# A change to a kernel

A Trainium2 kernel in raw Bass. Each change is traced through the code before it is run; then its result is given, and at the end why.

## The inputs

From the reference program:

~~~python
D_MODEL = 1024
BATCH = 1
SEQ = 256
DEPTH = 2
HEAD_DIM = 64
ROT_DIM = HEAD_DIM // 4
ROPE_THETA = 500000.0
NORM_EPS = 1e-6
NEG_INF = -1e30
MOBA_HEADS = 8
MOBA_BLOCK = 256
MOBA_TOPK = 3
MOBA_Q_CHUNK = 32
NSA_HEADS = 8
NSA_KV_HEADS = 2
NSA_GROUP = NSA_HEADS // NSA_KV_HEADS
NSA_CMP_LEN = 32
NSA_CMP_STRIDE = 16
NSA_CMP_HIDDEN = 256
NSA_SEL_BLOCK = 64
NSA_SEL_TOPK = 16
NSA_WINDOW = 512
NSA_Q_CHUNK = 32
NSA_FORCE = 1e4
DIFF_HEADS = 8
DIFF_QK_DIM = HEAD_DIM
DIFF_V_DIM = 2 * HEAD_DIM
DIFF_Q_CHUNK = 128
FFN_HIDDEN = -(-8 * D_MODEL // (3 * 256)) * 256
MOBA_W = MOBA_HEADS * HEAD_DIM
NSA_Q_W = NSA_HEADS * HEAD_DIM
NSA_KV_W = 3 * 2 * NSA_KV_HEADS * HEAD_DIM
NSA_GATE_W = 3 * NSA_HEADS
SPARSE_IN = 3 * MOBA_W + NSA_Q_W + NSA_KV_W + NSA_GATE_W
SPARSE_SPLITS = [MOBA_W, 2 * MOBA_W, 3 * MOBA_W, 3 * MOBA_W + NSA_Q_W, 3 * MOBA_W + NSA_Q_W + NSA_KV_W]
SPARSE_OUT = MOBA_W + NSA_Q_W
DIFF_OUT = DIFF_HEADS * DIFF_V_DIM
DEPTH_2 = 1
GRID_W = 64
EPS = 1e-6
def setup_inputs(seed=0):
    out = dict(first_inputs(seed))
    for name, value in second_inputs(seed + 1).items():
        if name != "x":
            out[name + "_2"] = value
    return out
def setup_inputs(seed=0):
    import zlib
    import numpy as np
    out = dict(_drawn_inputs(seed))
    spreads = {}
    factors = {'attn_norm': 3.66,
     'moba_q_norm': 8.0,
     'moba_k_norm': 8.0,
     'nsa_q_norm': 8.0,
     'nsa_k_norm': 8.0,
     'nsa_cmp_pos': 6.029,
     'diff_q_norm': 7.973,
     'diff_k_norm': 8.0,
     'diff_out_norm': 4.986,
     'ctx_2': 2.796,
     'c_ctx_2': 4.506,
     'ada_b_2': 3.192,
     'norm_g_2': 5.607,
     'dn_norm_g_2': 8.0,
     'final_g_2': 2.799}
    for name, (base, spread) in spreads.items():
        noise = np.random.default_rng([zlib.crc32(name.encode()), seed]).standard_normal(out[name].shape)
        drawn = base * np.exp(spread * noise) if base else spread * noise
        out[name] = jnp.asarray(drawn.astype(out[name].dtype))
    for name, factor in factors.items():
        out[name] = (out[name] * factor).astype(out[name].dtype)
    return out
~~~

## The kernel

This version passes the check below. Parts that the changes do not touch are left out, as marked.

~~~python
import math
from contextlib import ExitStack
import concourse.bass as bass
import numpy as np
from concourse import mybir
ALU = mybir.AluOpType
ACT = mybir.ActivationFunctionType
AX = mybir.AxisListType
F32 = mybir.dt.float32
F32R = mybir.dt.float32r
I32 = mybir.dt.int32
U32 = mybir.dt.uint32
P = 128
D = 1024
KT = D // P
S = 256
TT = S // P
EPS = 1e-6
NEG = -1e30
CW = 512
WIDE = CW // 2
AW = 2 * D
HEAD = 64
# ... lines 24 to 28 left out
FFN_CHUNKS = FFN // P
# ... lines 30 to 35 left out
DN_HEADS = 8
DN_CONV = 5
ROW = 64
NKEYS = 128
TOPK = 16
PHEADS = 8
EARLY = 64
SC = 384
class Stage:
    def __init__(self, nc, name):
        self.nc, self.name, self.stack, self.sems = nc, name, ExitStack(), []
# ... lines 47 to 50 left out
        for sem in self.sems:
# ... lines 52 to 55 left out
    def sb(self, name, shape, dtype=F32):
        return self.stack.enter_context(self.nc.sbuf_tensor(f"{self.name}_{name}", shape, dtype))
    def ps(self, name, shape):
        return self.stack.enter_context(self.nc.psum_tensor(f"{self.name}_{name}", shape, F32))
    def sem(self, name):
        self.sems.append(self.nc.alloc_semaphore(f"{self.name}_{name}"))
        return self.sems[-1]
# ... lines 63 to 67 left out
class InOrder:
    def __init__(self, engine, done):
        self.engine, self.done, self.n = engine, done, 0
# ... lines 71 to 73 left out
        self.engine.wait_ge(self.done, self.n)
class Counted:
    def __init__(self, engine, done):
        self.engine, self.done, self.n = engine, done, 0
    def at(self, instruction):
        instruction.then_inc(self.done, 1)
        self.n += 1
        return self.n
    def wait(self, n):
        if n:
            self.engine.wait_ge(self.done, n)
def row_chunk(weights, chunk):
    n, c = divmod(chunk, KT)
# ... lines 87 to 97 stand in the diff
        for n in self.starts:
            for _, row, columns in self.vectors:
                if n * AW < columns:
                    yield row[:, n * AW:(n + 1) * AW], self.bias[n * AW:(n + 1) * AW]
    def zero(self, pool):
        for part, _ in self.parts():
            pool.memset(part, 0.0).then_inc(self.zeroed, 1)
    def load_bias(self, sp):
        for n, (part, bias) in enumerate(self.parts()):
            sp.wait_ge(self.zeroed, n + 1)
            sp.dma_start(part[0:1, :], bias.unsqueeze(0)).then_inc(self.bias_loaded, 16)
    def load(self, sp, chunk):
# ... lines 110 to 120 stand in the diff
        if c == 0:
            dve.wait_ge(self.bias_loaded, 16 * len(list(self.parts())))
        for silu_c, row, columns in self.vectors:
            if n * AW >= columns:
                continue
            acc = row[:, n * AW:(n + 1) * AW]
            last = dve.scalar_tensor_tensor(acc, w, silu_c[:, c:c + 1], acc, ALU.mult, ALU.add)
        last.then_inc(self.folded, 1)
class Sums:
    def __init__(self, nc, k, st, row, jobs, banks):
        self.k, self.row, self.jobs, self.banks = k, row, jobs, banks
        self.psum = st.ps("sum_psum", [P, banks, CW])
        self.summed, self.moved = (st.sem(n) for n in ("summed", "sum_moved"))
    def sum(self, pe):
        for n, j in enumerate(self.jobs):
            if n >= self.banks:
                pe.wait_ge(self.moved, n - self.banks + 1)
            pe.matmul(self.psum[:, n % self.banks, :], self.k["ones"][:], self.row[:, j * CW:(j + 1) * CW], start=True,
                      stop=True).then_inc(self.summed, 1)
    def move(self, act):
        for n, j in enumerate(self.jobs):
            act.wait_ge(self.summed, n + 1)
            act.copy(self.row[:, j * CW:(j + 1) * CW], self.psum[:, n % self.banks, :]).then_inc(self.moved, 1)
class Feed:
    def __init__(self, st, name, sources, slots):
        self.sources, self.slots, self.ring = sources, slots, len(slots)
        self.loaded = [st.sem(f"{name}_loaded{i}") for i in range(self.ring)]
    def slot(self, j):
        return self.slots[j % self.ring]
    def load(self, sp, j):
        to = self.slot(j)[:, 0:self.sources[j].shape[-1]]
        sp.dma_start(to, self.sources[j]).then_inc(self.loaded[j % self.ring], 16)
# ... lines 153 to 155 left out
    def wait(self, engine, j):
        engine.wait_ge(self.loaded[j % self.ring], 16 * (j // self.ring + 1))
def ring_slots(st, name, columns, ring=3):
    w = st.sb(name, [P, ring, columns])
    return [w[:, i, :] for i in range(ring)]
PIECES = 4
# ... lines 162 to 171 left out
        "silu_c": pst.sb("silu_c", [P, 3, KT]),
        "x": pst.sb("x", [P, TT, D]),
    })
def opening(nc, k, ins, weights, gains, bias_row, feed):
    with Stage(nc, "open") as st:
# ... lines 177 to 182 left out
        ring = 4
# ... lines 184 to 187 left out
        vectors = st.ps("vectors", [P, 4, CW])
        psum = st.ps("psum", [P, 4, CW])
        slot_loaded = [st.sem(f"slot_loaded{i}") for i in range(ring)]
        pos_loaded, x_loaded, c_loaded, gains_loaded, b_loaded, filled, freq_set, reduced, tables, dve_done = (
            st.sem(n) for n in ("pos_loaded", "x_loaded", "c_loaded", "gains_loaded", "b_loaded", "filled",
                                "freq_set", "reduced", "tables", "dve_done"))
        c_ready, product, summed, squared, mean_ready, root_ready, h_ready, turned, hi_ready, copied = (
# ... lines 195 to 198 left out
        silu_c = k["silu_c"][:, 0, :]
# ... lines 200 to 208 left out
        def _(sp):
            def chunk(c):
# ... lines 211 to 330 left out
                dve.tensor_tensor(target(k["h_lo"], n), turned_tile(n), target(k["h_hi"], n).bitcast(F32),
                                  ALU.subtract).then_inc(copied, 1)
# ... lines 333 to 357 left out
                act.copy(target(k["h_hi"], n), turned_tile(n)).then_inc(hi_ready, 1)
def normed(nc, k, name, x, g, shift, scale, out_t=None, row=None, loads=(), feeds=()):
    with Stage(nc, name) as st:
# ... lines 361 to 364 left out
        squared, mean_ready, root_ready, h_ready, turned, copied, dve_done, hi_ready, extra = (
            st.sem(n) for n in ("squared", "mean_ready", "root_ready", "h_ready", "turned", "copied", "dve_done",
                                "hi_ready", "extra"))
        sums = Sums(nc, k, st, row[0], [row[1] + n for n in (2, 3, 0, 1)], 4) if row else None
# ... lines 369 to 391 left out
                act.copy(target(k["h_hi"] if out_t is None else out_t, n), turned_tile(n)).then_inc(hi_ready, 1)
# ... lines 393 to 403 left out
        def _(dve):
# ... lines 405 to 407 left out
                dve.tensor_tensor(target(k["h_lo"], n), turned_tile(n), target(k["h_hi"], n).bitcast(F32),
                                  ALU.subtract).then_inc(copied, 1)
# ... lines 410 to 412 left out
            def scaled_gain():
                if sums is None:
                    return done.at(dve.scalar_tensor_tensor(gs[:], scale, 1.0, g, ALU.add, ALU.mult))
                for half in range(2):
                    cols = slice(half * CW, (half + 1) * CW)
                    dve.wait_ge(sums.summed, half + 1)
                    at = done.at(dve.scalar_tensor_tensor(gs[:, cols], sums.psum[:, half, :], 1.0, g[:, cols], ALU.add,
# ... lines 420 to 450 left out
def turn(nc, k, name, z, blocks, out_t, transfers=()):
    with Stage(nc, name) as st:
        banks = 6
        psum = st.ps("psum", [P, banks, CW])
        turned, copied = st.sem("turned"), st.sem("copied")
        moved = st.sem("moved")
        pairs = [blocks[i:i + 2] for i in range(0, len(blocks), 2)]
# ... lines 458 to 489 left out
def project(nc, k, name, h_t, chunks, feed, residual=None, out=None, ada=None, row=None, loads=()):
    with Stage(nc, name) as st:
        beside = Modulation(nc, k, st, *ada) if ada else None
        sums = Sums(nc, k, st, row[0], row[1], 2) if row else None
        extra = st.sem("extra")
        halves = list(range(ada[2], ada[3])) if ada else []
        ring = feed.ring
        h_hi, h_lo = k["h_hi"], k["h_lo"]
        w_hi, w_lo = (st.sb(n, [P, 2, KT * WIDE], F32R) for n in ("w_hi", "w_lo"))
        tmp = st.sb("tmp", [P, 2, WIDE])
        psum = st.ps("psum", [P, 4, CW])
        h_hi_ready, h_split, w_hi_ready, w_split, product, taken, scaled, moved = (st.sem(n) for n in (
            "h_hi_ready", "h_split", "w_hi_ready", "w_split", "product", "taken", "scaled", "moved"))
        jobs = [(j, t) for j in range(len(chunks)) for t in range(TT)]
# ... lines 504 to 510 left out
        def low_w(engine, j):
            for p, cols in enumerate(parts(j)):
                engine.wait_ge(w_hi_ready, p + 1 if j == 0 else PIECES + j)
                engine.tensor_tensor(w_lo[:, j % 2, cols], feed.slot(j)[:, cols], w_hi[:, j % 2, cols].bitcast(F32),
                                     ALU.subtract).then_inc(w_split, 1)
                if j == 0 and h_t is not None:
                    low_h(engine, p)
# ... lines 518 to 590 left out
            def high_w(j):
                feed.wait(act, j)
                if j >= 2:
                    act.wait_ge(product, TT * (j - 1))
                for p, cols in enumerate(parts(j)):
                    act.copy(w_hi[:, j % 2, cols], feed.slot(j)[:, cols]).then_inc(w_hi_ready, 1)
                    if j == 0 and h_t is not None:
                        act.copy(h_hi[:, 2 * p:2 * p + 2, :], h_t[:, 2 * p:2 * p + 2, :]).then_inc(h_hi_ready, 1)
# ... lines 599 to 610 left out
        beside = Modulation(nc, k, st, *ada)
        folds = list(range(ada[2], ada[3]))
        ring = feed.ring
# ... lines 614 to 618 left out
        ends, at = {}, -1
# ... lines 620 to 624 left out
        h_hi, h_lo = k["h_hi"], k["h_lo"]
        w_hi, w_lo = (st.sb(n, [P, 2, KT * WIDE], F32R) for n in ("w_hi", "w_lo"))
        sq = st.sb("sq", [P, TT, most * HEAD])
# ... lines 628 to 630 left out
        banks = 8
        psum = st.ps("psum", [P, banks, CW])
        w_hi_ready, w_split, product, taken, moved, placed = (st.sem(n) for n in (
            "w_hi_ready", "w_split", "product", "taken", "moved", "placed"))
        gains_loaded, squared, summed, mean_ready, root_ready, factor_ready, rotated = (st.sem(n) for n in (
            "gains_loaded", "squared", "summed", "mean_ready", "root_ready", "factor_ready", "rotated"))
        jobs = [(j, t) for j in range(len(chunks)) for t in range(TT)]
# ... lines 638 to 683 left out
            def low_w(j):
                for p, cols in enumerate(parts(j)):
                    dve.wait_ge(w_hi_ready, p + 1 if j == 0 else PIECES + j)
                    dve.tensor_tensor(w_lo[:, j % 2, cols], feed.slot(j)[:, cols], w_hi[:, j % 2, cols].bitcast(F32),
                                      ALU.subtract).then_inc(w_split, 1)
# ... lines 689 to 743 left out
            def high_w(j):
                feed.wait(act, j)
                if j >= 2:
                    act.wait_ge(product, TT * (j - 1))
                for cols in parts(j):
                    act.copy(w_hi[:, j % 2, cols], feed.slot(j)[:, cols]).then_inc(w_hi_ready, 1)
# ... lines 750 to 791 left out
        beside = Modulation(nc, k, st, *ada)
# ... lines 793 to 882 left out
            def fold(first, last):
                for n in range(first, last):
                    beside.fold(dve, halves[n])
# ... lines 886 to 931 left out
    pairs = []
# ... lines 933 to 939 left out
        ring = 3
# ... lines 941 to 944 left out
        ps = st.ps("ps", [P, 2, 2, CW])
        pp = st.ps("pp", [P, 2, CW])
        po = st.ps("po", [P, 2, CW])
        scored, masked, neg_max, exped, probs, turned, pt_ready, attended, stored, dve_done = (
            st.sem(n) for n in ("scored", "masked", "neg_max", "exped", "probs", "turned", "pt_ready",
                                "attended", "stored", "dve_done"))
# ... lines 951 to 1066 left out
    h_hi, h_lo = h_split
    ring = 3
# ... lines 1069 to 1078 left out
        py = st.ps("py", [P, TT * 2, CW])
# ... lines 1080 to 1086 left out
        x, gate = u[:], v[:, 0, :]
# ... lines 1088 to 1216 left out
def chunked(source, width, first=0):
    return [(source[j], first + j * WIDE, WIDE) for j in range(width // WIDE)]
def fed(st, chunks, slots=None):
    return Feed(st, "in", [source for source, _, _ in chunks], slots or ring_slots(st, "w", KT * WIDE))
# ... lines 1221 to 1231 left out
                h_t = sb.sb("h_t", [P, KT, S])
# ... lines 1233 to 1274 left out
def feed_forward(nc, k, ins, layer, m, g, ada, row=None, loads=(), gate_row=None):
    with Stage(nc, f"ffnw{layer}") as sf:
        columns, rows = ins[f"ffn_columns{layer}"], ins[f"ffn_rows{layer}"]
        feeds = (Feed(sf, "u", [columns[i] for i in range(FFN_CHUNKS)], ring_slots(sf, "u", 2 * D)),
                 Feed(sf, "v", [rows[i] for i in range(FFN_CHUNKS)], ring_slots(sf, "v", D)))
# ... lines 1280 to 1283 left out
    tiles, ring = FFN_CHUNKS, feed_u.ring
    h_hi, h_lo = h_split
    first = ada[2]
    chunks = ada[3] - first
    with Stage(nc, name) as st:
        sums = Sums(nc, k, st, row, (10, 11), 2) if row is not None else None
# ... lines 1290 to 1295 left out
        py = st.ps("py", [P, TT * 2, CW])
# ... lines 1297 to 1300 left out
        beside = Modulation(nc, k, st, *ada)
# ... lines 1302 to 1438 left out
def head_norm(nc, k, name, o, gain, factor, gate=None, row=None, feeds=()):
    with Stage(nc, name) as st:
        sq = st.sb("sq", [P, TT, D])
        ss = st.sb("ss", [P, TT, HEADS])
        g = st.sb("g", [P, P])
        loaded, gated, mean_ready, root_ready, dve_done = (
            st.sem(n) for n in ("loaded", "gated", "mean_ready", "root_ready", "dve_done"))
        made = Sums(nc, k, st, row[0], row[1], 2) if row else None
# ... lines 1447 to 1487 left out
    h_hi, h_lo = k["h_hi"], k["h_lo"]
# ... lines 1489 to 1493 left out
        half = st.sb("half", [P, TT])
        ring = 3
# ... lines 1496 to 1502 left out
        w_hi, w_lo = (st.sb(n, [P, 2, D], F32R) for n in ("w_hi", "w_lo"))
        tmp = st.sb("tmp", [P, 2, CW])
        ps = st.ps("ps", [P, 2, CW])
# ... lines 1506 to 1516 left out
        w_loaded = [st.sem(f"w_loaded{i}") for i in range(ring)]
# ... lines 1518 to 1607 left out
            def low_w(h):
                pool.wait_ge(w_hi_ready, h + 1)
                pool.tensor_tensor(w_lo[:, h % 2, :], w[:, h % ring, :], w_hi[:, h % 2, :].bitcast(F32), ALU.subtract
                                   ).then_inc(w_split, 1)
# ... lines 1612 to 1715 left out
            def high_w(h):
                act.wait_ge(w_loaded[h % ring], 16 * (h // ring + 1))
                if h >= 2:
                    act.wait_ge(multiplied, h - 1)
                act.copy(w_hi[:, h % 2, :], w[:, h % ring, :]).then_inc(w_hi_ready, 1)
# ... lines 1721 to 1731 left out
def diff_layer(nc, k, ins, mod, next_mod, modc):
    x = k["x"]
    silu = k["silu_c"]
    ada = ((ins["ada_w2"], ins["ada_b2"]), [(silu[:, 1, :], next_mod, 6 * D), (silu[:, 2, :], modc, 2 * D)])
# ... lines 1736 to 1752 left out
XC = 2 * S
DH = 2 * DN_HEADS
TILES = 2 * TT
def delta_qkv(nc, k, ins, h_t, q_t, k_t, v_t, y, feed):
    with Stage(nc, "dnqkv") as st:
        ring = feed.ring
        h_hi, h_lo = (st.sb(n, [P, KT, XC], F32R) for n in ("h_hi", "h_lo"))
        w_hi, w_lo = (st.sb(n, [P, 2, KT * P], F32R) for n in ("w_hi", "w_lo"))
        taps = st.sb("taps", [P, 3 * KT, DN_CONV])
        psum = st.ps("psum", [P, 4, CW])
        taps_loaded, h_hi_ready, h_split, w_hi_ready, w_split, product, conved, silued, dve_done = (
# ... lines 1764 to 1780 left out
        def _(pe):
            for b in range(blocks):
# ... lines 1783 to 1786 left out
                bank = psum[:, b % 4, 0:n]
                for c in range(KT):
                    if b == 0:
                        pe.wait_ge(h_split, c + 1)
# ... lines 1791 to 1794 left out
                last.then_inc(product, 1)
        @block.vector
        def _(dve):
            step = InOrder(dve, dve_done)
            for c in range(KT):
                dve.wait_ge(h_hi_ready, c + 1)
                dve.tensor_tensor(h_lo[:, c, :], h_t[:, c, :], h_hi[:, c, :].bitcast(F32), ALU.subtract
                                  ).then_inc(h_split, 1)
            dve.wait_ge(taps_loaded, 16)
            mid = DN_CONV // 2
            for b in range(blocks):
                dve.wait_ge(product, b + 1)
# ... lines 1807 to 1810 left out
                for tap in (0, 1, 3, 4):
                    s = tap - mid
                    for lo, hi, row in ((0, S, ROW), (S, XC, S)):
                        if hi > n:
                            continue
                        to = y[:, b % 2, lo:hi].rearrange("p (r w) -> p r w", w=row)[:, :, max(0, -s):row - max(0, s)]
                        of = psum[:, b % 4, lo:hi].rearrange("p (r w) -> p r w", w=row)[
# ... lines 1818 to 1823 left out
        def _(act):
            def high_w(b):
                feed.wait(act, b)
                if b >= 2:
                    act.wait_ge(product, b - 1)
                act.copy(w_hi[:, b % 2, :], feed.slot(b)).then_inc(w_hi_ready, 1)
            high_w(0)
            for c in range(KT):
                act.copy(h_hi[:, c, :], h_t[:, c, :]).then_inc(h_hi_ready, 1)
            high_w(1)
            for b in range(blocks):
                kind, h = b // KT, b % KT
                n = S if b < KT else XC
                to = q_t[:, h, :] if kind == 0 else (k_t, v_t)[kind - 1][h // 4][:, h % 4, 0:n]
                if b + 2 < blocks:
# ... lines 1839 to 1858 stand in the diff
        len_q = st.sb("len_q", [P, TT, DH])
# ... lines 1860 to 1897 stand in the diff
                    at = t * DN_HEADS + h
# ... lines 1899 to 1904 stand in the diff
                    at = t * DH + d * DN_HEADS
                    pe.matmul(pg[:, at:at + DN_HEADS], k["incl"][:, d, :], a[:, t, d * DN_HEADS:(d + 1) * DN_HEADS],
# ... lines 1907 to 1920 stand in the diff
                           ACT.Copy, scale=0.0).then_inc(zeroed, 1)
            act.wait_ge(loaded, 48)
            act.activation(la[:], la[:], ACT.Exp).then_inc(exp_abs, 1)
# ... lines 1924 to 1937 stand in the diff
            act.wait_ge(go_ready, 3)
            act.copy(parts[:, 0:TT, 2, 0, :], to_go[:, 0:TT, 2, :]).then_inc(hi_ready, 1)
            act.activation(k_scale[:], to_go[:, :, 1, :], ACT.Exp).then_inc(exps, 1)
            act.activation(q_scale[:], to_go[:, 0:TT, 2, :], ACT.Exp).then_inc(exps, 1)
# ... lines 1942 to 1959 stand in the diff
                of = e[:, :, lo:lo + DH]
                step(dve.tensor_scalar(of, v, -1.0, None, ALU.mult))
                last = dve.tensor_tensor(of, of, v, ALU.min)
            last.then_inc(neg_abs, 1)
            step(dve.tensor_scalar(low_b[:], ba[:, :, 0:DH], 0.0, None, ALU.min))
            dve.wait_ge(exp_abs, 3)
            dve.tensor_scalar(e[:], e[:], 1.0, None, ALU.add).then_inc(one_plus, 1)
# ... lines 1967 to 1974 stand in the diff
                                     ALU.mult).then_inc(g_ready, 1)
            dve.wait_ge(norm_logged, 2)
            step(dve.tensor_tensor(low_b[:], low_b[:], e[:, :, 0:DH], ALU.subtract))
            for d in range(2):
                heads = slice(d * DN_HEADS, (d + 1) * DN_HEADS)
# ... lines 1980 to 2002 stand in the diff
    done_by = [sum(1 for j in jobs if j[0] <= u) for u in range(len(units))]
    BANKS, RING = 4, 3
    with Stage(nc, "dnmat") as st:
        dt = st.sb("dt", [P, RING, 2, 2, P])
        pick = st.sb("pick", [P, DH])
        sel = st.sb("sel", [P, DH, P], F32R)
        minus = st.sb("minus", [P, DH, P], F32R)
        eye = st.sb("eye", [P, P], F32R)
        masks = st.sb("masks", [P, 2, 2, P], F32R)
        pgram = st.ps("pgram", [P, 2, CW])
        pkq = st.ps("pkq", [P, 2, CW])
        pexp = st.ps("pexp", [P, BANKS, CW])
# ... lines 2015 to 2021 left out
        def _(pe):
# ... lines 2023 to 2039 left out
            for j, (u, d, kind) in enumerate(jobs):
# ... lines 2041 to 2046 left out
                bank = pexp[:, j % BANKS, :]
# ... lines 2048 to 2058 left out
        def _(dve):
            dve.tensor_tensor(pick[:], k["ident"][:, 0:DH], k["ident"][:, DH:2 * DH], ALU.add).then_inc(sel_made, 1)
            dve.wait_ge(sel_made, 1)
            dve.tensor_copy(sel[:], pick[:].unsqueeze(2).broadcast_to([P, DH, P])).then_inc(sel_ready, 1)
            for j, (u, d, kind) in enumerate(jobs):
                pair, h0 = units[u]
                grid = (pgram if kind else pkq)[:, u % 2, :].rearrange("p (h t s) -> p h t s", h=2, t=2)
                to = (at_m if kind else qd)[:, 2 * pair:2 * pair + 2, d, h0:h0 + 2, :].rearrange("p t h s -> p h t s")
# ... lines 2067 to 2200 left out
            dve.tensor_tensor(eye[:], k["ident"][:, 0:BLK], k["ident"][:, BLK:P], ALU.add).then_inc(eye_ready, 1)
# ... lines 2202 to 2235 left out
def delta_recurrence(nc, k, dg, q_t, k_t, k_tok, v_tok, inv_t, qd, o):
    order = {0: [2, 3, 0, 1], 1: [3, 2, 1, 0]}
    jobs = [(order[d][s], d, g) for s in range(TILES) for d in range(2) for g in range(2)]
    n_jobs = len(jobs)
    FIRST, LAST = 4, n_jobs - 4
    with Stage(nc, "dnrec") as st:
# ... lines 2242 to 2336 left out
        def _(act):
# ... lines 2338 to 2362 left out
            for i in range(n_jobs + 1):
                if i < n_jobs:
# ... lines 2365 to 2369 left out
                    act.copy(vn[:, i % 2], four(pvn[:])).then_inc(vn_ready, 1)
# ... lines 2371 to 2375 left out
        def _(dve):
            done = Counted(dve, dve_done)
            def right_side(i):
# ... lines 2379 to 2382 left out
                scaled = done.at(dve.tensor_tensor(r, four(pks[:, i % 2, :]), factor("k_scale", i), ALU.mult))
                dve.wait_ge(bv_ready, i + 1)
                done.wait(scaled)
                dve.tensor_tensor(r, bv[:, i % 2], r, ALU.subtract).then_inc(rhs_ready, 1)
            def finish(i):
# ... lines 2388 to 2397 left out
                if t < TT:
                    n = outs(i)
                    dve.wait_ge(out_made, n + 1)
                    dve.wait_ge(q_ready, n + 1)
                    to, inner = four(o[:, t, cols]), four(poi[:, n % 2, :])
                    if any(job[0] == t and job[2] == g for job in jobs[:i]):
                        dve.wait_ge(out_done, n)
                        part = done.at(dve.tensor_tensor(to, to, inner, ALU.add))
                        done.wait(part)
                        inner = to
                    dve.tensor_tensor(to, inner, tmp[:, n % 2], ALU.add).then_inc(out_done, 1)
            for i in range(n_jobs + 2):
                if FIRST <= i < n_jobs:
# ... lines 2411 to 2417 stand in the diff
        turned, copied, moved = st.sem("turned"), st.sem("copied"), st.sem("moved")
        jobs = [(v_t, out, t, g) for v_t, out in pairs for t in range(TILES) for g in range(2)]
# ... lines 2420 to 2425 stand in the diff
        def _(pe):
            for n, (v_t, _, t, g) in enumerate(jobs):
                if n >= banks:
                    prior = n - banks
                    pe.wait_ge(copied if prior % 2 == 0 else moved, prior // 2 + 1)
                for h in range(4):
                    last = pe.transpose(psum[:, n % banks, h * P:(h + 1) * P],
                                        v_t[g][:, h, t * P:(t + 1) * P], k["ident"][:])
                last.then_inc(turned, 1)
        @block.vector
        def _(dve):
            for n in range(0, len(jobs), 2):
                _, out, t, g = jobs[n]
                dve.wait_ge(turned, n + 1)
                dve.tensor_copy(out[:, t, g * CW:(g + 1) * CW], psum[:, n % banks, :]).then_inc(copied, 1)
        @block.scalar
        def _(act):
            for n in range(1, len(jobs), 2):
                _, out, t, g = jobs[n]
                act.wait_ge(turned, n + 1)
                act.copy(out[:, t, g * CW:(g + 1) * CW], psum[:, n % banks, :]).then_inc(moved, 1)
def delta_layer(nc, k, ins, mod, modc, free):
    x = k["x"]
    m = [mod[:, i * D:(i + 1) * D] for i in range(6)]
    with Stage(nc, "dn") as st:
        o = modc[:].rearrange("p (t d) -> p t d", t=TT)
        gate = mod[:, 0:2 * D].rearrange("p (t d) -> p t d", t=TT)
        with Stage(nc, "dna") as sa:
            q_t = free[:, TILES * D:6 * D].rearrange("p (h s) -> p h s", h=DN_HEADS)
            k_t = sa.sb("k_t", [P, DN_HEADS, XC])
            k_halves = [k_t[:, 0:4, :], k_t[:, 4:8, :]]
            v_tok = sa.sb("v_tok", [P, TILES, D])
            dg = {n: sa.sb(n, [P, TILES, DH]) for n in ("beta", "k_scale", "exp_rest", "exp_last")}
            dg["q_scale"] = sa.sb("q_scale", [P, TT, DH])
            dg["rows"] = sa.sb("rows", [P, 2 * TILES + TT, P], F32R)
            with Stage(nc, "dnb") as sb:
                h_t = sb.sb("h_t", [P, KT, XC])
                feed = Feed(sb, "qkv", [ins["dn_w_qkv"][b] for b in range(3 * KT)],
                            [free[:, i * D:(i + 1) * D] for i in range(1, 4)])
                with Stage(nc, "dnc") as sc:
                    ctx = sc.sb("ctx", [P, TT, D])
                    g = free[:, 0:D]
                    normed(nc, k, "dnorm", x, g, m[0], m[1], h_t[:, :, 0:S], row=(mod, 0),
                           loads=[(ctx[:], ins["ctx"].rearrange("(t p) d -> p t d", p=P))])
                    normed(nc, k, "dcnorm", ctx, g, None, None, h_t[:, :, S:XC], row=(modc, 0), feeds=(feed,))
                v_t = [row.rearrange("p (h s) -> p h s", h=4) for row in (modc[:, 0:2 * D], mod[:, 0:2 * D])]
                delta_qkv(nc, k, ins, h_t, q_t, k_halves, v_t, v_tok[:, 0, :].rearrange("p (a n) -> p a n", a=2), feed)
# ... lines 2473 to 2483 stand in the diff
            delta_inverse(nc, k, at_m)
            delta_recurrence(nc, k, dg, q_t, k_t, k_tok, v_tok, at_m, qd, o)
        h_t = st.sb("o_t", [P, KT, S])
        chunks = chunked(ins["dn_w_out"], D)
        feed = fed(st, chunks)
        head_norm(nc, k, "dnon", o, ins["dn_norm_g"], 1.0, gate=gate, row=(mod, (4, 5, 10, 11)), feeds=(feed,))
        turn(nc, k, "dnot", o, [i * P for i in range(KT)], h_t)
        project(nc, k, "dnout", h_t, chunks, feed, residual=(x, m[2]),
                loads=[(m[0], ins["norm_g2"][1].partition_broadcast(P))], row=(mod, (6, 7, 8, 9)))
def peer_scores(nc, k, ins, scores, feed, copies):
    with Stage(nc, "pq") as st:
        ring = feed.ring
        per = WIDE // P
        blocks = 16
        n_chunks = blocks // per
        h_hi, h_lo = k["h_hi"], k["h_lo"]
        w_hi, w_lo = (st.sb(n, [P, 2, KT * WIDE], F32R) for n in ("w_hi", "w_lo"))
        q_t = st.sb("q_t", [P, 16, S])
# ... lines 2502 to 2504 left out
        keys_loaded, w_hi_ready, w_split, product, q_ready, scored, stored, copied = (
            st.sem(n) for n in ("keys_loaded", "w_hi_ready", "w_split", "product", "q_ready", "scored", "stored",
# ... lines 2507 to 2509 left out
        def _(sp):
            for j in range(ring, n_chunks):
                sp.wait_ge(w_split, PIECES + j - ring)
                feed.load(sp, j)
            sp.dma_start(keys[:], ins["peer_keys"]).then_inc(keys_loaded, 16)
            for to, of in copies:
                sp.dma_start(to, of).then_inc(copied, 16)
# ... lines 2517 to 2521 left out
        def _(dve):
            for j in range(n_chunks):
                for p, cols in enumerate(parts(j)):
                    dve.wait_ge(w_hi_ready, p + 1 if j == 0 else PIECES + j)
                    dve.tensor_tensor(w_lo[:, j % 2, cols], feed.slot(j)[:, cols], w_hi[:, j % 2, cols].bitcast(F32),
                                      ALU.subtract).then_inc(w_split, 1)
        @block.tensor
        def _(pe):
            for b in range(blocks):
                j = b // per
                if j:
                    pe.wait_ge(w_split, PIECES + j)
                if b >= 4:
                    pe.wait_ge(q_ready, b - 3)
                bank = psum[:, b % 4, 0:S]
# ... lines 2537 to 2556 left out
        def _(act):
            def high_w(j):
                feed.wait(act, j)
                if j >= 2:
                    act.wait_ge(product, per * (j - 1))
                for cols in parts(j):
                    act.copy(w_hi[:, j % 2, cols], feed.slot(j)[:, cols]).then_inc(w_hi_ready, 1)
# ... lines 2564 to 2574 left out
def peer_route(nc, k, ins, scores, chosen, early, hid_kept):
    with Stage(nc, "route") as st:
        ring = 3
        h_hi, h_lo = k["h_hi"], k["h_lo"]
# ... lines 2579 to 2590 left out
        total = st.sb("total", [P, PHEADS])
# ... lines 2592 to 2598 left out
        shifted, exped, picked, turned, dve_done, u_hi_ready, u_split, rows_ready, acted = (
            st.sem(n) for n in ("shifted", "exped", "picked", "turned", "dve_done", "u_hi_ready", "u_split",
                                "rows_ready", "acted"))
# ... lines 2602 to 2615 left out
            def step(instruction):
                done.wait(done.at(instruction))
# ... lines 2618 to 2740 left out
        first = st.sb("first", [P, 4, per, NKEYS])
        second = st.sb("second", [P, 4, per, NKEYS])
        psum = st.ps("psum", [P, 4, CW])
        hot, product, stored = (st.sem(n) for n in ("hot", "product", "stored"))
# ... lines 2745 to 2788 left out
        loaded, squared, mean_ready, root_ready, ready, stored, dve_done = (
            st.sem(n) for n in ("loaded", "squared", "mean_ready", "root_ready", "ready", "stored", "dve_done"))
# ... lines 2791 to 2910 left out
~~~

## The check

Each version is built for the chip and then run in the instruction-level simulator with its race detector on. The run must end, and the outputs must be finite and agree with the reference within bounds. A version can fail by a data race, a semaphore race, a deadlock, NaN or inf, wrong values, a read of memory that it has not written, or a refusal by the build. The simulator fills memory that was never written with NaN and refuses most reads of bytes that still belong to an earlier tile.

## Change 1, to the kernel above

~~~diff
--- before.py
+++ after.py
@@ -87,11 +87,14 @@
     tiles = AW // WIDE
     return weights[n * tiles:(n + 1) * tiles, :, c, :].rearrange("j p n -> p j n")
 class Modulation:
-    def __init__(self, nc, k, st, weights, vectors, first, last):
+    def __init__(self, nc, k, st, weights, vectors, first, last, slots=None):
         (self.weights, self.bias), self.vectors, self.first = weights, vectors, first
         self.starts = [n for n in range(3) if first <= n * KT < last]
         self.zeroed, self.bias_loaded = st.sem("ada_zeroed"), st.sem("ada_bias_loaded")
-        self.w = st.sb("ada_w", [P, 2, AW // WIDE, WIDE])
+        if slots is None:
+            w = st.sb("ada_w", [P, 2, AW])
+            slots = [w[:, i, :] for i in range(2)]
+        self.slots = slots
         self.w_loaded = [st.sem(f"ada_w_loaded{i}") for i in range(2)]
         self.folded = st.sem("ada_folded")
     def parts(self):
@@ -110,11 +113,12 @@
         at = chunk - self.first
         if at >= 2:
             sp.wait_ge(self.folded, at - 1)
-        sp.dma_start(self.w[:, at % 2], row_chunk(self.weights, chunk)).then_inc(self.w_loaded[at % 2], 16)
+        to = self.slots[at % 2].rearrange("p (j n) -> p j n", n=WIDE)
+        sp.dma_start(to, row_chunk(self.weights, chunk)).then_inc(self.w_loaded[at % 2], 16)
     def fold(self, dve, chunk):
         at = chunk - self.first
         n, c = divmod(chunk, KT)
-        w = self.w[:, at % 2].rearrange("p j n -> p (j n)")
+        w = self.slots[at % 2]
         dve.wait_ge(self.w_loaded[at % 2], 16 * (at // 2) + 16)
         if at and c:
             dve.wait_ge(self.folded, at)
@@ -1839,20 +1843,18 @@
                     high_w(b + 2)
                 act.wait_ge(conved, b + 1)
                 act.activation(to, y[:, b % 2, 0:n], ACT.Silu).then_inc(silued, 1)
-def delta_gates(nc, k, ins, h_t, q_t, k_tok, dg, ada):
+def delta_gates(nc, k, ins, h_t, q_t, k_tok, dg, ada, small, chunks, feed, out, spare):
     beta, k_scale, q_scale, exp_rest, exp_last, rows = (dg[n] for n in (
         "beta", "k_scale", "q_scale", "exp_rest", "exp_last", "rows"))
+    w, dt, la, loaded = small
     wide = [P, TILES, DH]
+    h_hi, h_lo = k["h_hi"], k["h_lo"]
     with Stage(nc, "dngate") as st:
-        w = st.sb("w", [P, KT, 2 * DH])
-        dt = st.sb("dt", [P, DH])
-        la = st.sb("la", [P, DH])
         a = st.sb("a", wide)
         e = st.sb("e", [P, TILES, 2 * DH])
         low_b = st.sb("low_b", wide)
         eps = st.sb("eps", [P, 2])
-        square_q = st.sb("square_q", [P, DN_HEADS, S])
-        square_k = st.sb("square_k", [P, 2, D])
+        square_k = st.sb("square_k", [P, 2, CW])
         sum_k = st.sb("sum_k", [P, TILES, DN_HEADS])
         log_q = st.sb("log_q", [P, TT, DN_HEADS])
         len_k = st.sb("len_k", wide)
@@ -1860,38 +1862,72 @@
         to_go = st.sb("to_go", [P, TILES, 3, DH])
         parts = st.sb("parts", [P, TILES, 3, P // DH, DH], F32R)
         zero = st.sb("zero", [P, 1])
-        pba = st.ps("pba", [P, CW])
-        pq = st.ps("pq", [P, CW])
-        pg = st.ps("pg", [P, CW])
-        pl = st.ps("pl", [P, CW])
+        ba_t = st.sb("ba_t", [2 * DH, XC])
+        w_hi, w_lo = (st.sb(n, [P, 2, KT * WIDE], F32R) for n in ("w_hi", "w_lo"))
+        pshort = st.ps("pshort", [P, CW])
         pr = st.ps("pr", [P, 3, CW])
-        loaded, made, product, q_squared, q_summed, k_summed, neg_abs, exp_abs, one_plus, logged, norm_logged, g_ready, \
-            sums, zeroed, go_ready, hi_ready, parts_ready, turned, rest_ready, exps, dve_done = (st.sem(n) for n in (
-                "loaded", "made", "product", "q_squared", "q_summed", "k_summed", "neg_abs", "exp_abs", "one_plus",
-                "logged", "norm_logged", "g_ready", "sums", "zeroed", "go_ready", "hi_ready", "parts_ready", "turned",
-                "rest_ready", "exps", "dve_done"))
+        pgate = st.ps("pgate", [P, 4, CW])
+        pba, pq, pg, pl = (pshort[:, lo:hi] for lo, hi in ((0, 128), (128, 144), (192, 256), (256, 320)))
+        made, ba_made, ba_moved, product, k_squared, q_squared, q_summed, k_summed, neg_abs, exp_abs, one_plus, \
+            logged, norm_logged, g_ready, sums, zeroed, go_ready, hi_ready, parts_ready, turned, rest_ready, exps, \
+            dve_done = (st.sem(n) for n in (
+                "made", "ba_made", "ba_moved", "product", "k_squared", "q_squared", "q_summed", "k_summed", "neg_abs",
+                "exp_abs", "one_plus", "logged", "norm_logged", "g_ready", "sums", "zeroed", "go_ready", "hi_ready",
+                "parts_ready", "turned", "rest_ready", "exps", "dve_done"))
+        h_hi_ready, h_split, w_hi_ready, w_split, projected, taken, moved = (st.sem(n) for n in (
+            "h_hi_ready", "h_split", "w_hi_ready", "w_split", "projected", "taken", "moved"))
         turns = [(t, v) for t in range(TILES) for v in range(3 if t < TT else 2)]
-        beside = Modulation(nc, k, st, *ada)
+        beside = Modulation(nc, k, st, *ada, slots=[spare, feed.slot(2)])
+        square_q = spare.rearrange("p (h s) -> p h s", h=DN_HEADS)
+        jobs = [(j, t) for j in range(len(chunks)) for t in range(TT)]
+        ring = feed.ring
         block = st.block()
+        def pieces(j):
+            n = KT * WIDE
+            step = n // PIECES if j == 0 else n
+            return [slice(at, at + step) for at in range(0, n, step)]
         @block.sync
         def _(sp):
-            sp.dma_start(w[:].rearrange("p c n -> p (c n)"), ins["dn_w_ba"]).then_inc(loaded, 16)
-            sp.dma_start(dt[:], ins["dn_dt_bias"].partition_broadcast(P)).then_inc(loaded, 16)
-            sp.dma_start(la[:], ins["dn_a_log"].partition_broadcast(P)).then_inc(loaded, 16)
-            for chunk in range(ada[2], ada[3]):
+            for j in range(ring, len(chunks)):
+                sp.wait_ge(w_split, PIECES + j - ring)
+                feed.load(sp, j)
+            sp.wait_ge(q_summed, 1)
+            beside.load(sp, ada[2])
+            sp.wait_ge(w_split, PIECES + 2)
+            for chunk in range(ada[2] + 1, ada[3]):
                 beside.load(sp, chunk)
         @block.gpsimd
         def _(pool):
             pool.memset(eps[:, 0:1], EPS).then_inc(made, 1)
             pool.memset(eps[:, 1:2], EPS * P).then_inc(made, 1)
+            for n in range(2 * TILES):
+                of = k_tok[:, n // 2, n % 2 * CW:(n % 2 + 1) * CW]
+                if n >= 2:
+                    pool.wait_ge(k_summed, n - 1)
+                pool.tensor_tensor(square_k[:, n % 2], of, of, ALU.mult).then_inc(k_squared, 1)
         @block.tensor
         def _(pe):
+            def job(n):
+                j, t = jobs[n]
+                if j:
+                    pe.wait_ge(w_split, PIECES + j)
+                if n >= 4:
+                    pe.wait_ge(taken if n % 2 == 0 else moved, n // 2 - 1)
+                bank = pgate[:, n % 4, 0:WIDE]
+                tokens = slice(t * P, (t + 1) * P)
+                for c in range(KT):
+                    if n == 0 and c % 2 == 0:
+                        pe.wait_ge(w_split, c // 2 + 1)
+                        pe.wait_ge(h_split, c // 2 + 1)
+                    cols = slice(c * WIDE, (c + 1) * WIDE)
+                    pe.matmul(bank, h_hi[:, c, tokens], w_hi[:, j % 2, cols], start=(c == 0), stop=False)
+                    pe.matmul(bank, h_hi[:, c, tokens], w_lo[:, j % 2, cols], start=False, stop=False)
+                    last = pe.matmul(bank, h_lo[:, c, tokens], w_hi[:, j % 2, cols], start=False, stop=(c == KT - 1))
+                last.then_inc(projected, 1)
             pe.wait_ge(loaded, 48)
-            for t in range(TILES):
-                for c in range(KT):
-                    last = pe.matmul(pba[:, t * 2 * DH:(t + 1) * 2 * DH], h_t[:, c, t * P:(t + 1) * P], w[:, c, :],
-                                     start=(c == 0), stop=(c == KT - 1))
-            last.then_inc(product, 1)
+            for c in range(KT):
+                last = pe.matmul(pr[0:2 * DH, 0, :], w[:, c, :], h_t[:, c, :], start=(c == 0), stop=(c == KT - 1))
+            last.then_inc(ba_made, 1)
             pe.wait_ge(q_squared, 1)
             for t in range(TT):
                 for h in range(DN_HEADS):
@@ -1899,6 +1935,13 @@
                     last = pe.matmul(pq[:, at:at + 1], square_q[:, h, t * P:(t + 1) * P], k["ones"][:, 0:1], start=True,
                                      stop=True)
             last.then_inc(q_summed, 1)
+            pe.wait_ge(ba_moved, 1)
+            for t in range(TILES):
+                last = pe.transpose(pba[:, t * 2 * DH:(t + 1) * 2 * DH], ba_t[:, t * P:(t + 1) * P],
+                                    k["ident"][0:2 * DH, 0:2 * DH])
+            last.then_inc(product, 1)
+            for n in range(3):
+                job(n)
             pe.wait_ge(g_ready, 1)
             for t in range(TILES):
                 for d in range(2):
@@ -1907,14 +1950,33 @@
                               start=True, stop=True)
             pe.matmul(pl[:, 0:TILES * DH], k["ones"][:], a[:].rearrange("p t n -> p (t n)"), start=True,
                       stop=True).then_inc(sums, 1)
+            for n in range(3, 6):
+                job(n)
             pe.wait_ge(parts_ready, 2)
             for n, (t, v) in enumerate(turns):
                 last = pe.transpose(pr[:, n // 4, n % 4 * P:(n % 4 + 1) * P],
                                     parts[:, t, v].rearrange("p a n -> p (a n)").bitcast(F32), k["ident"][:])
             last.then_inc(turned, 1)
+            for n in range(6, len(jobs)):
+                job(n)
         @block.scalar
         def _(act):
-            act.activation(square_q[:], q_t, ACT.Square).then_inc(q_squared, 1)
+            def high_w(j):
+                feed.wait(act, j)
+                if j >= 2:
+                    act.wait_ge(projected, TT * (j - 1))
+                for p, cols in enumerate(pieces(j)):
+                    act.copy(w_hi[:, j % 2, cols], feed.slot(j)[:, cols]).then_inc(w_hi_ready, 1)
+                    if j == 0:
+                        act.copy(h_hi[:, 2 * p:2 * p + 2, :], h_t[:, 2 * p:2 * p + 2, 0:S]).then_inc(h_hi_ready, 1)
+            def move(n):
+                j, t = jobs[n]
+                act.wait_ge(projected, n + 1)
+                act.copy(out[:, t, chunks[j][1]:chunks[j][1] + WIDE], pgate[:, n % 4, 0:WIDE]).then_inc(moved, 1)
+            act.activation(square_q, q_t, ACT.Square).then_inc(q_squared, 1)
+            high_w(0)
+            act.wait_ge(ba_made, 1)
+            act.copy(ba_t[:], pr[0:2 * DH, 0, :]).then_inc(ba_moved, 1)
             act.copy(zero[:], k["ident"][:, 0:1]).then_inc(zeroed, 1)
             act.wait_ge(zeroed, 1)
             act.activation(parts[:].rearrange("p t v a n -> p (t v a n)"), zero[:].broadcast_to([P, TILES * 3 * P]),
@@ -1924,14 +1986,17 @@
             act.wait_ge(neg_abs, 2)
             act.activation(beta[:], beta[:], ACT.Exp, scale=-1.0).then_inc(exp_abs, 1)
             act.activation(e[:], e[:], ACT.Exp).then_inc(exp_abs, 1)
+            high_w(1)
             act.wait_ge(made, 2)
             act.wait_ge(q_summed, 1)
             act.activation(log_q[:].rearrange("p t h -> p (t h)"), pq[:, 0:TT * DN_HEADS], ACT.Ln, bias=eps[:, 1:2],
                            scale=float(P)).then_inc(norm_logged, 1)
-            act.wait_ge(k_summed, TILES)
+            act.wait_ge(k_summed, 2 * TILES)
             act.activation(sum_k[:], sum_k[:], ACT.Ln, bias=eps[:, 0:1]).then_inc(norm_logged, 1)
             act.wait_ge(one_plus, 1)
             act.activation(e[:], e[:], ACT.Ln).then_inc(logged, 1)
+            move(1)
+            high_w(2)
             act.wait_ge(zeroed, 2)
             act.wait_ge(go_ready, 2)
             act.copy(parts[:, :, 0:2, 0, :], to_go[:, :, 0:2, :]).then_inc(hi_ready, 1)
@@ -1942,18 +2007,37 @@
             act.wait_ge(rest_ready, 1)
             act.activation(exp_last[:].rearrange("p t n -> p (t n)"), pl[:, 0:TILES * DH], ACT.Exp).then_inc(exps, 1)
             act.activation(exp_rest[:], exp_rest[:], ACT.Exp).then_inc(exps, 1)
+            move(3)
+            high_w(3)
+            move(5)
+            move(7)
         @block.vector
         def _(dve):
             step = InOrder(dve, dve_done)
-            for t in range(TILES):
-                sq = square_k[:, t % 2]
-                step(dve.tensor_tensor(sq, k_tok[:, t], k_tok[:, t], ALU.mult))
-                dve.tensor_reduce(sum_k[:, t], sq.rearrange("p (h d) -> p h d", h=DN_HEADS), AX.X, ALU.add
-                                  ).then_inc(k_summed, 1)
-            for chunk in range(ada[2], ada[2] + 2):
-                beside.fold(dve, chunk)
+            def low_w(j):
+                for p, cols in enumerate(pieces(j)):
+                    dve.wait_ge(w_hi_ready, p + 1 if j == 0 else PIECES + j)
+                    dve.tensor_tensor(w_lo[:, j % 2, cols], feed.slot(j)[:, cols], w_hi[:, j % 2, cols].bitcast(F32),
+                                      ALU.subtract).then_inc(w_split, 1)
+                    if j == 0:
+                        dve.wait_ge(h_hi_ready, p + 1)
+                        dve.tensor_tensor(h_lo[:, 2 * p:2 * p + 2, :], h_t[:, 2 * p:2 * p + 2, 0:S],
+                                          h_hi[:, 2 * p:2 * p + 2, :].bitcast(F32), ALU.subtract).then_inc(h_split, 1)
+            def take(n):
+                j, t = jobs[n]
+                dve.wait_ge(projected, n + 1)
+                dve.tensor_copy(out[:, t, chunks[j][1]:chunks[j][1] + WIDE], pgate[:, n % 4, 0:WIDE]).then_inc(taken, 1)
+            def sum_of_squares(t):
+                for half in range(2):
+                    dve.wait_ge(k_squared, 2 * t + half + 1)
+                    dve.tensor_reduce(sum_k[:, t, 4 * half:4 * half + 4],
+                                      square_k[:, half].rearrange("p (h d) -> p h d", h=4), AX.X, ALU.add
+                                      ).then_inc(k_summed, 1)
+            low_w(0)
+            sum_of_squares(0)
+            sum_of_squares(1)
             dve.wait_ge(product, 1)
-            ba = pba[:, 0:TILES * 2 * DH].rearrange("p (t n) -> p t n", t=TILES)
+            ba = pba.rearrange("p (t n) -> p t n", t=TILES)
             dve.tensor_copy(beta[:], ba[:, :, 0:DH]).then_inc(neg_abs, 1)
             step(dve.tensor_tensor(a[:], ba[:, :, DH:2 * DH], dt[:].unsqueeze(1).broadcast_to(wide), ALU.add))
             for lo, v in ((0, ba[:, :, 0:DH]), (DH, a[:])):
@@ -1967,8 +2051,10 @@
             step(dve.tensor_scalar(beta[:], beta[:], 1.0, None, ALU.add))
             step(dve.reciprocal(beta[:], beta[:]))
             step(dve.tensor_scalar(a[:], a[:], 0.0, None, ALU.max))
-            for chunk in range(ada[2] + 2, ada[3]):
-                beside.fold(dve, chunk)
+            sum_of_squares(2)
+            sum_of_squares(3)
+            low_w(1)
+            beside.fold(dve, ada[2])
             dve.wait_ge(logged, 1)
             step(dve.tensor_tensor(a[:], a[:], e[:, :, DH:2 * DH], ALU.add))
             dve.scalar_tensor_tensor(a[:], a[:], -1.0, la[:].unsqueeze(1).broadcast_to(wide), ALU.mult,
@@ -1980,23 +2066,32 @@
                 step(dve.tensor_scalar(len_k[:, :, heads], sum_k[:], -0.5, None, ALU.mult))
                 step(dve.tensor_scalar(len_q[:, :, heads], log_q[:], -0.5, None, ALU.mult))
             step(dve.tensor_tensor(low_b[:], low_b[:], len_k[:], ALU.add))
+            take(0)
+            take(2)
             dve.wait_ge(sums, 1)
-            total = pl[:, 0:TILES * DH].rearrange("p (t n) -> p t n", t=TILES)
-            so_far = pg[:, 0:TILES * DH].rearrange("p (t n) -> p t n", t=TILES)
+            total = pl.rearrange("p (t n) -> p t n", t=TILES)
+            so_far = pg.rearrange("p (t n) -> p t n", t=TILES)
             dve.tensor_tensor(to_go[:, :, 0], so_far, len_k[:], ALU.subtract).then_inc(go_ready, 1)
             dve.tensor_tensor(to_go[:, :, 1], so_far, low_b[:], ALU.add).then_inc(go_ready, 1)
             dve.tensor_tensor(to_go[:, 0:TT, 2], so_far[:, 0:TT], len_q[:], ALU.add).then_inc(go_ready, 1)
             dve.wait_ge(go_ready, 3)
             dve.tensor_tensor(exp_rest[:], total, to_go[:, :, 0], ALU.subtract).then_inc(rest_ready, 1)
+            low_w(2)
             dve.wait_ge(hi_ready, 2)
             dve.tensor_tensor(parts[:, :, 0:2, 1, :], to_go[:, :, 0:2, :], parts[:, :, 0:2, 0, :].bitcast(F32),
                               ALU.subtract).then_inc(parts_ready, 1)
             dve.tensor_tensor(parts[:, 0:TT, 2, 1, :], to_go[:, 0:TT, 2, :], parts[:, 0:TT, 2, 0, :].bitcast(F32),
                               ALU.subtract).then_inc(parts_ready, 1)
+            take(4)
+            low_w(3)
+            beside.fold(dve, ada[2] + 1)
             dve.wait_ge(turned, 1)
             dve.wait_ge(exps, 4)
             for v, n in ((0, 4), (1, 4), (2, len(turns) - 8)):
                 step(dve.tensor_copy(rows[:, 4 * v:4 * v + n, :], pr[:, v, 0:n * P].rearrange("p (n s) -> p n s", n=n)))
+            for chunk in range(ada[2] + 2, ada[3]):
+                beside.fold(dve, chunk)
+            take(6)
 def delta_matrices(nc, k, dg, q_t, k_t, at_m, qd):
     units = [(pair, h) for pair in range(TILES // 2) for h in range(0, DN_HEADS, 2)]
     jobs = [(u, d, kind) for u, (pair, _) in enumerate(units) for d in range(2) for kind in ((0, 1) if pair == 0 else (1,))]
@@ -2411,7 +2506,7 @@
                     right_side(i)
                 if i >= 2:
                     finish(i - 2)
-def turn_back(nc, k, name, pairs, feeds):
+def turn_back(nc, k, name, pairs, feeds, transfers=()):
     with Stage(nc, name) as st:
         banks = 6
         psum = st.ps("psum", [P, banks, CW])
@@ -2420,6 +2515,8 @@
         block = st.block()
         @block.sync
         def _(sp):
+            for to, of, arrived in transfers:
+                sp.dma_start(to, of).then_inc(arrived, 16)
             for feed in feeds:
                 feed.begin(sp)
         @block.tensor
@@ -2473,11 +2570,18 @@
                 k_tok = free[:, 0:TILES * D].rearrange("p (t d) -> p t d", t=TILES)
                 chunks = chunked(ins["dn_w_gate"], D)
                 with Stage(nc, "dnw") as sf:
-                    feed = fed(sf, chunks)
-                    turn_back(nc, k, "dnv", [(v_t, v_tok), (k_halves, k_tok)], (feed,))
-                    project(nc, k, "dngp", h_t[:, :, 0:S], chunks, feed, out=gate)
-                delta_gates(nc, k, ins, h_t, q_t, k_tok, dg,
-                            ((ins["ada_w2"], ins["ada_b2"]), [(k["silu_c"][:, 1, :], mod, 6 * D)], 20, 24))
+                    feed = fed(sf, chunks, ring_slots(sf, "w", KT * WIDE, 2))
+                    w_ba = sf.sb("w_ba", [P, KT, 2 * DH])
+                    dt, la = (sf.sb(n, [P, DH]) for n in ("dt", "la"))
+                    ba_loaded = sf.sem("ba_loaded")
+                    turn_back(nc, k, "dnv", [(v_t, v_tok), (k_halves, k_tok)], (feed,), transfers=[
+                        (w_ba[:].rearrange("p c n -> p (c n)"), ins["dn_w_ba"], ba_loaded),
+                        (dt[:], ins["dn_dt_bias"].partition_broadcast(P), ba_loaded),
+                        (la[:], ins["dn_a_log"].partition_broadcast(P), ba_loaded)])
+                    delta_gates(nc, k, ins, h_t, q_t, k_tok, dg,
+                                ((ins["ada_w2"], ins["ada_b2"]), [(k["silu_c"][:, 1, :], mod, 6 * D)], 20, 24),
+                                (w_ba, dt, la, ba_loaded), chunks, feed, gate,
+                                modc[:])
             at_m = sa.sb("at_m", [P, TILES, 2, DN_HEADS, P])
             qd = sa.sb("qd", [P, TT, 2, DN_HEADS, P])
             delta_matrices(nc, k, dg, q_t, k_t, at_m, qd)
~~~

### Trace

1. Inventory, in diff order.
 - `Modulation` gains `slots=None`; the default is `ada_w` [P, 2, 2048]. `load` and `fold` address `self.slots[at % 2]`.
 - `delta_gates` takes `small, chunks, feed, out, spare`. It drops `w`, `dt`, `la` and `square_q`, halves `square_k`, and adds `ba_t`, `w_hi`, `w_lo`.
 - PSUM becomes `pshort` (1 bank), `pr` (3), `pgate` (4). `pba, pq, pg, pl` are columns of `pshort`.
 - All five engines get the gate projection interleaved. Pool squares k, and the b/a product is made transposed in `pr`, then turned.
 - `turn_back` gains `transfers`. `delta_layer` uses a ring of 2, `sf` tensors and `ba_loaded`, and drops the `project` call.

2. Slot shapes. `AW` = 2048 and `KT * WIDE` = 2048, so a feed slot and `modc[:]` (2 * D = 2048) both rearrange to [P, 8, 256]. `square_q` is 8 x 256 = 2048 in `spare`. Existing callers pass a four-part `ada`, so the new keyword stays None for them. Shapes agree.

3. Who owns the bytes of `spare`? `modc` held `v_t[0]`, consumed by `turn_back` in the stage before; `o` uses it afterwards. Inside, ACT writes `square_q` (`q_squared`), PE reads it (`q_summed`), and SP waits `q_summed, 1` before `beside.load(sp, 20)`. That chain closes it.

4. `feed.slot(2)` with ring 2 is slot 0. Is chunk 2 of the gate weights overwritten? Chunks 0 and 1 come from `begin`. SP loads j=2 at `w_split` >= 4, and j=3 at >= 5. Modulation chunk 21 goes to slot 0 after `w_split` >= 6. The counts are 4 for chunk 0, 5 after chunk 1, 6 after chunk 2, and the sixth subtract follows ACT's copy through `w_hi_ready` 6. Both readers are finished. Chunk 22 waits `folded` 1 and uses `spare`; chunk 23 waits `folded` 2 and uses slot 0. Slot 1 keeps gate chunk 3. No overwrite.

5. Fold targets: n=2, c=4..7 give mod columns 4096:6144. The gate output is mod 0:2048, whose earlier `v_t[1]` has already been turned. `starts` is empty, so no zeroing or bias is needed. The two writers are disjoint.

6. Small operands. `w_ba`, `dt` and `la` each add 16 to `ba_loaded`. PE and ACT wait 48, the full total. DVE reads `dt` after `product`, which PE issues after its wait of 48; DVE's `la` read follows `logged`, issued by ACT after both its wait and the Exp. Semaphore and tensors live in `sf`, covering both inner stages.

7. Transposed product: `w[:, c, :]` [128, 32] and `h_t[:, c, :]` [128, 512] give `pr[0:32, 0, :]`, exactly one bank of fp32. ACT copies to `ba_t` [32, 512] on `ba_made`. PE waits `ba_moved`, then turns [32,128] with a 32x32 identity into [128,32] four times, 128 columns. The later use of `pr` is far behind `ba_moved`. Legal and ordered.

8. Pool squares: n=0,1 run free; n=2 waits `k_summed` 1, n=7 waits 6. DVE's half h of tile t waits `k_squared` 2t+h+1. The last count is 8, matching ACT's `2 * TILES`. Pool touches only SBUF, as the Trainium skill's GPSIMD page requires.

9. PE jobs: n=0..7 over (j, t). Job 0 waits pieces 1..4 of both splits. Job 2 waits `w_split` 5. Job 4 waits 6 and `taken` 1; job 5 `moved` 1. Job 6 waits 7 and `taken` 2; job 7 `moved` 2. Consumers are take(0), take(2), take(4), take(6) and move(1), move(3), move(5), move(7), so each count names the bank's prior reader. `high_w(2)` waits `projected` 2 before replacing parity 0; `high_w(3)` waits 4 for parity 1; `low_w` inherits each through `w_hi_ready`.

10. Can the interleave deadlock?
 - ACT: square, high_w(0), `ba_made`, copy, then `neg_abs` 2. DVE runs low_w(0) and tiles 0 and 1, then waits `product`, which needs ACT's `ba_moved`, issued before ACT's `neg_abs` wait.
 - ACT runs both Exps, high_w(1), then waits `k_summed` 8. DVE passes `exp_abs` 3, `one_plus`, tiles 2 and 3, low_w(1), fold(20), then `logged`. SP has already cleared `w_split` 5 and `q_summed`.
 - PE finishes jobs 0..2 after low_w(1). ACT move(1) and high_w(2) need only jobs 0 and 1. DVE take(2) needs job 2. PE then takes `g_ready`, `sums` and job 3; DVE low_w(2) follows `sums`, freeing jobs 4 and 5.
 - PE waits `parts_ready` after job 5; DVE supplies it before take(4). ACT move(3), high_w(3), DVE low_w(3), PE turns, jobs 6 and 7, then fold(22), fold(23), take(6), move(7). Every wait has an earlier source.

11. The shared bank `pshort`. PE writes `pq`, then `pba`; readers start later: DVE on `product`, ACT after `neg_abs` 2, itself after `product`. PE's `pg`/`pl` writes wait `g_ready`, behind `logged`, behind ACT's read of `pq` and all DVE reads of `pba`. ACT's read of `pl` waits `rest_ready`, issued by DVE's last `pshort` reader. Every write against a read is ordered.

12. Is every read pair ordered? DVE's `step(dve.tensor_scalar(low_b[:], ba[:, :, 0:DH], ...` follows the increment to `neg_abs` 2. ACT's Ln of `pq` waits only `neg_abs` 2, `made` and `q_summed`. Nothing orders those reads of one bank. The Trainium skill's PSUM page says such reads collide if simultaneous. Two Exps and a 2048-column copy stand before the Ln, while DVE's read is 64 elements and next in its queue, so overlap is improbable. No write is involved. `scaled_gain` reads `sums.psum[:, half, :]` on `summed`, and `Sums.move` waits only the same semaphore for that bank, which suggests unordered reads are tolerated; the lines calling `move` are left out. This stays a risk.

13. Does sharing disturb accumulation? `start=True` clears the bank's bits, but each `pshort` operation is complete in one instruction or is a transpose. Accumulating groups stand alone in `pgate` banks and in `pr` bank 0. Nothing is lost.

14. Space: PSUM 1+3+4 = 8 banks. The dngate phase, with `sf`, holds 64,972 bytes; the former `project` phase held 24,576 + 32,768 + 2,048 = 59,392. Growth is 5,580 bytes; the printed persistent tensors are about 137 KiB, giving about 201 KiB against roughly 208. Some allocations are left out, so no exact total.

15. Weighing: the slot reuse, bank ring and interleave close by counts. The riskiest new access is modulation chunk 21 into gate slot 0, closed by `sp.wait_ge(w_split, PIECES + 2)`. What remains is the unordered read pair of step 12, possible but far apart in time, and the unseen space total. The forecast is a pass.

Verdict before the run: it passes the check (chance of passing: 75 in 100).

### Result

The version failed with a data race.

~~~text
PsumBankConflict: PSUM bank conflict (core 0): Activation READ(dngate_pshort) and the earlier DVE READ(dngate_pshort) both use PSUM bank 0, partitions 0-31, and nothing orders them: the earlier instruction is DVE instruction #1038 and engine Activation is only synchronized with DVE instructions through #1037.
Prior Instruction I-10965 : DVE TensorScalarPtr out=[dt.float32@dngate_low_b_set:[[64, 128], [1, 64]]] in=[dt.float32@dngate_pshort_set:[[512, 128], [32, 4], [1, 16]], 0] op0=AluOpType.min reverse0=False op1=AluOpType.bypass reverse1=False apply_transpose=False is_tensor_scalar_addr=False is_scalar_tensor_tensor=False is_tensor_tensor_scan=False negate_second_output=False  update:S[dngate_dve_done]++1
Current Instruction I-10900 : ACT Activation wait:S[dngate_q_summed]>=1 out=[dt.float32@dngate_log_q_set:[[16, 128], [1, 16]]] in=[dt.float32@dngate_pshort_set+128:[[512, 128], [1, 16]], dt.float32@dngate_eps_set+1:[[2, 128], [1, 1]], 128, 0] func=ActivationFunctionType.Ln  update:S[dngate_norm_logged]++1
~~~

## Trying a fix

Step 12 found this pair: DVE #1038, the `low_b` minimum of `ba`, against ACT's Ln of `pq`, both reads of `dngate_pshort`, bank 0. ACT is synchronized only through #1037, which raises `neg_abs` to 2. The `low_b` read must precede that increment.

~~~diff
--- before.py
+++ after.py
@@ -2041,4 +2041,5 @@
             dve.tensor_copy(beta[:], ba[:, :, 0:DH]).then_inc(neg_abs, 1)
             step(dve.tensor_tensor(a[:], ba[:, :, DH:2 * DH], dt[:].unsqueeze(1).broadcast_to(wide), ALU.add))
+            step(dve.tensor_scalar(low_b[:], ba[:, :, 0:DH], 0.0, None, ALU.min))
             for lo, v in ((0, ba[:, :, 0:DH]), (DH, a[:])):
                 of = e[:, :, lo:lo + DH]
@@ -2046,5 +2047,4 @@
                 last = dve.tensor_tensor(of, of, v, ALU.min)
             last.then_inc(neg_abs, 1)
-            step(dve.tensor_scalar(low_b[:], ba[:, :, 0:DH], 0.0, None, ALU.min))
             dve.wait_ge(exp_abs, 3)
             dve.tensor_scalar(e[:], e[:], 1.0, None, ALU.add).then_inc(one_plus, 1)
~~~

Every DVE read of `ba` now precedes the second `neg_abs` increment, for which ACT waits before its Ln of `pq`. DVE's next reads of the bank follow `logged`, and ACT's read of `pl` follows `rest_ready`. No count, wait or byte of space changes, and `low_b` depends only on `ba`. The run reached the simulator, so space is probably settled. A later fault hidden by this one is the remaining risk. Chance of passing: 87 in 100.

The patched version passed the check.

The run confirms that moving the `low_b` minimum ahead of the `neg_abs` loop clears the conflict and that no further fault shows in the simulator; the patched version was not run on a chip. It cures the fault. ACT's two Exps now start behind that minimum and can no longer overlap it, while the shared bank, the slot reuse and the interleave all stay. No wait or bank is added.

## Why change 1 failed

The rule is in the Trainium skill's PSUM page: two engines must not access one bank and 32-partition quadrant at once, "reads against reads included". Before the change `pba` and `pq` were separate banks, so the reads of DVE and ACT needed no order between them.

On a chip an overlap raises `PSUM_COLLISION` and can return wrong data. Two Exps and a 2048-column copy lie between, so overlap is unlikely but nothing forbids it; not run.

The trace in hindsight. Step 12 found the exact pair and then let it go. It wrote "No write is involved" and that a passing pair "suggests unordered reads are tolerated". The PSUM page it cited in that same step says collisions cover reads against reads. Distance in time was allowed to stand in for the missing order, though the race check asks for a semaphore path. The inference from `scaled_gain` and `Sums.move` had no basis, since the step itself noted that the calls to `move` were not printed.

No ACT wait from `neg_abs` up to the Ln of `pq` covers the `low_b` read in the failing version. `act.wait_ge(k_summed, 2 * TILES)` would cover it, but it stands after that Ln, so it orders only the Ln of `sum_k` and what follows. Step 10, which listed ACT waiting `k_summed` 8 right after `high_w(1)`, left out this Ln in between. The patched version needs no such wait, because the read comes before the count that ACT already awaits.

Step 11 concluded only that every write against a read is ordered; the one pair of reads that it ordered was ACT's read of `pl` against DVE's earlier reads. Step 1 was loose in saying that all five engines get the gate projection: Pool has no part in it and only sets `eps` and squares k. Step 15 ranked the slot reuse as the riskiest access, although the count closed it and left the read pair open. Step 14's 64,972 and 59,392 recount correctly.

To carry over. When a change packs results that had their own PSUM banks into one bank, list every pair of accesses from different engines to the same 32-partition quadrant of it, reads against reads too, and require a semaphore path for each; distance in time is no order.
